# A change to a kernel

A Trainium2 kernel in raw Bass for eight cores. Each change is traced through the code before it is run; then its result is given, and at the end why.

## The inputs

From the reference program:

~~~python
D_MODEL = 1024
BATCH = 8
SEQ = 2048
DEPTH = 2
CTX_LEN = 256
GRID_W = 64
INNER = D_MODEL
HEAD_DIM = 64
A_WIDTH = INNER // 2
B_WIDTH = INNER - A_WIDTH
B_HEADS = B_WIDTH // HEAD_DIM
B_KV_HEADS = B_HEADS // 4
KV_WIDTH = B_KV_HEADS * HEAD_DIM
CONV_WIDTH = 31
Q_BLOCK = 128
ROPE_THETA = 10000.0
C_WIDTH = INNER // 2
C_GROUPS = 4
C_GROUP_DIM = C_WIDTH // C_GROUPS
D_WIDTH = INNER - C_WIDTH
D_HEADS = D_WIDTH // HEAD_DIM
NA_ROWS = 8
NA_COLS = 16
EPS = 1e-6
NEG_INF = -1e30
N_AB = (DEPTH + 1) // 2
N_CD = DEPTH // 2
AB_Q_OFF = 2 * A_WIDTH
AB_K_OFF = AB_Q_OFF + B_WIDTH
AB_V_OFF = AB_K_OFF + KV_WIDTH
AB_Z_OFF = AB_V_OFF + KV_WIDTH
AB_IN = AB_Z_OFF + INNER
CD_Q_OFF = C_WIDTH
CD_K_OFF = CD_Q_OFF + D_WIDTH
CD_V_OFF = CD_K_OFF + D_WIDTH
CD_Z_OFF = CD_V_OFF + D_WIDTH
CD_IN = CD_Z_OFF + INNER
def setup_inputs(seed: int = 0) -> dict:
    key = jax.random.key(seed)
    ks = iter(jax.random.split(key, 32))
    nrm = lambda shape, s: jax.random.normal(next(ks), shape, jnp.float32) * s
    gain = lambda shape: 1.0 + nrm(shape, 0.05)
    return {
        "x": nrm((BATCH, SEQ, D_MODEL), 1.0),
        "c": nrm((BATCH, D_MODEL), 1.0),
        "ctx": nrm((BATCH, CTX_LEN, D_MODEL), 1.0),
        "c_ctx": nrm((D_MODEL,), 1.0),
        "ab_w_ada": nrm((N_AB, D_MODEL, 3 * D_MODEL), 0.5 * D_MODEL ** -0.5),
        "ab_b_ada": nrm((N_AB, 3 * D_MODEL), 0.01),
        "ab_norm_g": gain((N_AB, D_MODEL)),
        "ab_w_in": nrm((N_AB, D_MODEL, AB_IN), D_MODEL ** -0.5),
        "ab_conv_w": nrm((N_AB, CONV_WIDTH, A_WIDTH), CONV_WIDTH ** -0.5),
        "ab_conv_b": nrm((N_AB, A_WIDTH), 0.01),
        "ab_ln_g": gain((N_AB, A_WIDTH)),
        "ab_ln_b": nrm((N_AB, A_WIDTH), 0.01),
        "ab_q_norm_g": gain((N_AB, HEAD_DIM)),
        "ab_k_norm_g": gain((N_AB, HEAD_DIM)),
        "ab_w_out": nrm((N_AB, INNER, D_MODEL), INNER ** -0.5),
        "cd_w_ada": nrm((N_CD, D_MODEL, 3 * D_MODEL), 0.5 * D_MODEL ** -0.5),
        "cd_b_ada": nrm((N_CD, 3 * D_MODEL), 0.01),
        "cd_norm_g": gain((N_CD, D_MODEL)),
        "cd_w_in": nrm((N_CD, D_MODEL, CD_IN), D_MODEL ** -0.5),
        "cd_w_fourier": nrm((N_CD, C_GROUPS, C_GROUP_DIM, C_GROUP_DIM), C_GROUP_DIM ** -0.5),
        "cd_rpb": nrm((N_CD, D_HEADS, 2 * NA_ROWS - 1, 2 * NA_COLS - 1), 0.1),
        "cd_w_out": nrm((N_CD, INNER, D_MODEL), INNER ** -0.5),
        "final_norm_g": gain((D_MODEL,)),
    }
~~~

## The kernel

This version passes the check below. Parts that the changes do not touch are left out, as marked.

~~~python
import numpy as np
from contextlib import ExitStack
import ml_dtypes
import concourse.bass as bass
import concourse.mybir as mybir
from concourse.bass_utils import run_bass_kernel_spmd
F32 = mybir.dt.float32
BF16 = mybir.dt.bfloat16
AF = mybir.ActivationFunctionType
ALU = mybir.AluOpType
AX = mybir.AxisListType
D = 1024
S = 2048
LC = 256
T = S + LC
NT = 18
NTL = 16
KC = 8
# ... lines 19 to 22 left out
BLOCKS = [(0, 512), (512, 512), (1024, 512), (1536, 512), (2048, 256)]
# ... lines 24 to 31 left out
    def alloc(self, free_shape, dtype):
        n = int(np.prod(free_shape))
        sz = 4 if dtype == F32 else 2
        self.off = (self.off + 63) // 64 * 64
        nb = n * sz
        assert self.off + nb <= self.n, (self.off, nb, self.n)
        v = self.t[:, self.off // 2:(self.off + nb) // 2]
        self.off += nb
        if dtype == F32:
            v = v.bitcast(F32)
        if len(free_shape) == 2:
            v = v.rearrange("p (a b) -> p a b", a=free_shape[0])
        elif len(free_shape) == 3:
            v = v.rearrange("p (a b c) -> p a b c", a=free_shape[0], b=free_shape[1])
        return v
class Own:
    def __init__(self, sem):
        self.sem = sem
# ... lines 50 to 54 left out
V_CB, V_LNG, V_LNB = 48, 52, 56
V_GQ, V_GK = 92, 94
NV = 96
# ... lines 58 to 94 left out
def build():
    nc = bass.Bass("TRN2", target_bir_lowering=False)
    stack = ExitStack()
    def din(name, shape, dt=F32):
        return nc.dram_tensor(name, list(shape), dt, kind="ExternalInput").ap()
    def sb(name, shape, dt):
        return stack.enter_context(nc.sbuf_tensor(name, list(shape), dt))
    def sem(name):
        return stack.enter_context(nc.semaphore(name))
# ... lines 104 to 112 left out
    w_ada_d = [din("w_ada0", [D, 3072]), din("w_ada1", [D, 3072])]
# ... lines 114 to 125 left out
    xs1 = nc.dram_tensor("xs1", [S, D], F32, kind="Internal").ap()
# ... lines 127 to 129 left out
    YT = sb("YT", [128, KC, T], BF16)
# ... lines 131 to 133 left out
    XTB = sb("XTB", [128, 2 * D], F32)
    XT = [XTB[:, 0:D], XTB[:, D:2 * D]]
    VT = sb("VT", [128, NV], F32)
# ... lines 137 to 139 left out
    identb = sb("identb", [128, 128], BF16)
# ... lines 141 to 148 left out
    RS = sb("RS", [128, NT], F32)
    SC32 = sb("SC32", [128, 16], F32)
    SCB = sb("SCB", [128, KC, 2], BF16)
# ... lines 152 to 155 left out
    AR = Arena(ARt, AR_BYTES)
    PSt = [stack.enter_context(nc.psum_tensor(f"PS{i}", [128, 1024], F32)) for i in range(4)]
    def bank(i):
        return PSt[i // 2][:, (i % 2) * 512:(i % 2 + 1) * 512]
    def bankb(i):
        return bank(i).bitcast(BF16)
# ... lines 162 to 174 left out
    def wload(pool, Wt, s, src, c0, n, d0=0):
        pool.dma_start(out=Wt[:, :, d0:d0 + n],
                       in_=src.rearrange("(k q) n -> q k n", q=128)[:, :, c0:c0 + n]).then_inc(s, 16)
# ... lines 178 to 183 left out
    VA0 = AR.alloc([NT, 192], BF16)
# ... lines 185 to 189 left out
    AR.off = a_qt
    ROWS32 = AR.alloc([3, D], F32)
    VL = AR.alloc([128], F32)
    AR.off = a_temps
    XEXTRA = [AR.alloc([D], F32), AR.alloc([D], F32)]
    AR.off = a_temps + 14 * 1024
    GBC = AR.alloc([D], F32)
    YTf = YT[:].rearrange("p c t -> p (c t)")
    SLOT = [YTf[:, 4096 * i:4096 * (i + 1)].rearrange("p (k n) -> p k n", k=KC) for i in range(4)]
    SCR = YTf[:, 16384:18432].rearrange("p (a b) -> p a b", a=16)
    S0X = YTf[:, 0:2048].bitcast(F32)
    A0X = YTf[:, 2048:4096].bitcast(F32)
    HB0 = [YTf[:, 12288:13312], YTf[:, 13312:14336]]
# ... lines 203 to 214 stand in the diff
    ar_pe, ar_b, ar_t, ar_st = sem("row_products"), sem("row_bias_landed"), sem("rows_done"), sem("rows_stored")
# ... lines 216 to 223 stand in the diff
            xt_at[ph, t] = xt_count[xslot(ph, t)]
    def xsrc(l, t):
        if l == 0:
# ... lines 227 to 238 stand in the diff
        if t > 0:
            act.wait_ge(nm_sq, t)
        act.activation(NJUNK[:], xn0(t), AF.Square, accum_out=SS[:, t:t + 1]).then_inc(nm_sq, 1)
    def act_ht(act, n, t):
        act.wait_ge(nm_tr, n + 1)
        bk = 5 if n < NT else 7
        act.activation(HT[:, :, t * 128:(t + 1) * 128], bankb(bk).rearrange("p (k q) -> p k q", k=KC), AF.Copy).then_inc(nm_ev, 1)
    def pool_rstd(pool, n, t):
        pool.wait_ge(nm_sq, n + 1)
        pool.tensor_scalar(MSQ[:, t:t + 1], SS[:, t:t + 1], 1.0 / D, EPS, op0=ALU.mult, op1=ALU.add).then_inc(nm_ms, 1)
        pool.wait_ge(nm_ms, n + 1)
        pool.tensor_tensor(RS[:, t:t + 1], MSQ[:, t:t + 1], NHB[:, 0:1], op=ALU.pow).then_inc(nm_rs, 1)
    def dve_modulate0(dve, t):
        dve.wait_ge(nm_rs, t + 1)
        if t == 0:
            dve.wait_ge(ad_s, 6)
            dve.wait_ge(ad_pe, 8)
        dve.scalar_tensor_tensor(xn0(t), xn0(t), RS[:, t:t + 1], A0[wsel(t)], op0=ALU.mult, op1=ALU.mult).then_inc(nm_t, 1)
        dve.wait_ge(nm_t, t + 1)
        if t >= 2:
            dve.wait_ge(nm_tr, t - 1)
        dve.tensor_tensor(HB0[t % 2], xn0(t), S0[wsel(t)], op=ALU.add).then_inc(nm_hb, 1)
    def pe_transpose0(pe, t):
        pe.wait_ge(nm_hb, t + 1)
# ... lines 263 to 266 left out
        m.then_inc(nm_tr, 1)
    def sp_setup(sp):
        sp.dma_start(out=ident32[:], in_=ident_d).then_inc(d_id, 16)
        sp.dma_start(out=VL[0:NV, :], in_=vecs).then_inc(d_vl, 16)
        sp.dma_start(out=ROWS32[0:1], in_=ada0_rows_d.rearrange("(o r) n -> o r n", o=1)).then_inc(d_rw, 16)
        for t in range(4):
            sp_x0(sp, t)
        sp.dma_start(out=MASK32[:], in_=mask32_d).then_inc(d_cw4, 16)
        sp.dma_start(out=W4T[:], in_=conv_w4_d).then_inc(d_cw4, 16)
    def pool_setup(pool):
        pool.memset(NHB[:], -0.5).then_inc(su_pool, 1)
        for i in range(4):
            pool.dma_start(out=SLOT[i], in_=w_ada_d[0].rearrange("(k q) n -> q k n", q=128)[:, :, i * 512:(i + 1) * 512]).then_inc(d_ss[i], 16)
# ... lines 280 to 282 left out
        for c0, c1 in ((0, 15), (2063, 2078), (2334, 2352)):
            pool.memset(GLB[:, :, c0:c1], 0.0).then_inc(cv_z, 1)
        pool.memset(VA0, 1.0).then_inc(cv_z, 1)
# ... lines 286 to 292 stand in the diff
        pe.wait_ge(d_id, 16)
        pe.wait_ge(d_vl, 16)
        pe.transpose(bank(0)[:, 0:NV], VL[0:NV, :], ident32[0:NV, 0:NV]).then_inc(su_pe, 1)
        pe.wait_ge(d_rw, 16)
# ... lines 297 to 301 left out
        for blk in range(4):
            row = ROWS32[0:1, blk // 2, (blk % 2) * 512:(blk % 2 + 1) * 512]
            for w in range(2):
# ... lines 305 to 309 left out
                for k in range(KC):
                    m = pe.matmul(bank(blk + 4 * w), SCR[:, w * 8 + k, :], SLOT[blk][:, k, :], start=False, stop=(k == KC - 1))
                m.then_inc(ad_pe, 1)
# ... lines 313 to 315 left out
    def dve_setup(dve):
# ... lines 317 to 324 left out
        dve.tensor_copy(identb[:], ident32[:]).then_inc(su_dve, 1)
        dve.wait_ge(su_pe, 1)
        dve.tensor_copy(VT[:], bank(0)[:, 0:NV]).then_inc(su_dve, 1)
        dve.wait_ge(su_act, 1)
        dve.tensor_copy(SCB[:, :, 0], SC32[:, 0:8])
        dve.tensor_copy(SCB[:, :, 1], SC32[:, 8:16]).then_inc(su_dve, 1)
        dve.tensor_copy(SCR, SC32[:, 0:16].unsqueeze(2).broadcast_to([128, 16, 128])).then_inc(su_dve, 1)
        def scale(w, half):
            dve.wait_ge(ad_pe, 5 + 2 * half + w)
            sl = slice(half * 512, (half + 1) * 512)
            dve.scalar_tensor_tensor(A0[w][:, sl], bank(2 + half + 4 * w), 1.0, GBC[:, sl], op0=ALU.add, op1=ALU.mult).then_inc(ad_a, 1)
# ... lines 336 to 341 left out
        scale(1, 1)
        for t in range(1, 4):
            dve_modulate0(dve, t)
    def act_setup(act):
        act.preload_act_table_set('silu_and_others')
        act.wait_ge(su_dve, 4)
        act.activation(SC32[:], VT[:, 0:16], AF.Silu).then_inc(su_act, 1)
        def shift(w, half):
            act.wait_ge(ad_pe, 1 + 2 * half + w)
# ... lines 351 to 354 left out
        for t in range(4):
            act_square0(act, t)
            if t == 1:
                shift(0, 0)
                shift(1, 0)
# ... lines 360 to 375 stand in the diff
        else:
            sp.wait_ge(ar_t, ROW_T[r - 1])
        sp.dma_start(out=BROW[0:2, :], in_=rows_b_d[r]).then_inc(ar_b, 16)
        if r in (4, 5):
            sp.dma_start(out=GROW[0:2, :], in_=rows_g_d[r - 4]).then_inc(ar_b, 16)
        sp.wait_ge(ar_t, ROW_T[r])
        sp.dma_start(out=ada_rows[:, r * 512:(r + 1) * 512], in_=ROWT[0:2, :]).then_inc(ar_st, 16)
# ... lines 383 to 394 stand in the diff
        dve.wait_ge(ar_b, ROW_B[r])
        if r > 0:
            dve.wait_ge(ar_st, 16 * r)
        dve.tensor_tensor(ROWT[0:2, :], bank(7)[0:2, :], BROW[0:2, :], op=ALU.add).then_inc(ar_t, 1)
        if r in (4, 5):
            dve.wait_ge(ar_t, ROW_T[r] - 1)
            dve.scalar_tensor_tensor(ROWT[0:2, :], ROWT[0:2, :], 1.0, GROW[0:2, :], op0=ALU.add, op1=ALU.mult).then_inc(ar_t, 1)
# ... lines 402 to 406 left out
    px_free, px_out, pv_pe, pv_act = sem("qk_psum_read"), sem("qk_ready"), sem("v_projected"), sem("v_copied")
    AR.off = a_temps
# ... lines 409 to 412 left out
    T1s = [AR.alloc([512], F32), AR.alloc([512], F32)]
    WKV = AR.alloc([KC, 256], BF16)
    AR.off = a_temps
# ... lines 416 to 423 stand in the diff
    SWAP = [i ^ 1 for i in range(32)]
    def pool_l0(pool):
# ... lines 426 to 434 stand in the diff
        wload(pool, W1, d_w1, w_in_d[1], 0, 512)
        pool.wait_ge(cv_x4[0], 1024)
# ... lines 437 to 451 stand in the diff
            cc, (c0, cn, blocks) = h // 2, HALVES[h % 2]
            if h >= 2:
                sp.wait_ge(cv_tap, 5 * (cc - 1) + (2 if h % 2 == 0 else 5))
            for sh in range(4):
                for g in range(4):
                    sp.dma_start(out=X4s[h % 2][32 * sh:32 * (sh + 1), g, 0:cn],
                                 in_=GLB[32 * g:32 * (g + 1), cc, c0 + sh:c0 + sh + cn]).then_inc(cv_x4[h % 2], 16)
    def pe_l0(pe):
# ... lines 460 to 465 left out
        for b, (b0, bn) in enumerate(BLOCKS):
            for cc in range(4):
                n = 4 * b + cc
                if cc == 0:
                    pe.wait_ge(nm_ev, min(4 * b + 4, NT))
# ... lines 471 to 475 left out
                for k in range(KC):
                    m = pe.matmul(bank(0)[:, 0:bn], W0[:, k, 512 + cc * 128:512 + (cc + 1) * 128], HT[:, k, b0:b0 + bn],
# ... lines 478 to 481 left out
                for k in range(KC):
                    m = pe.matmul(bank(1)[:, 0:bn], W0[:, k, cc * 128:(cc + 1) * 128], HT[:, k, b0:b0 + bn],
                                  start=(k == 0), stop=(k == KC - 1))
# ... lines 485 to 490 stand in the diff
                q = 5 * b + i
                if b == 0 and i == 1:
                    pe.wait_ge(d_w1, w1_at['q0'])
                if q >= 3:
                    pe.wait_ge(px_free, q - 2)
                for k in range(KC):
                    w = WKV[:, k, 0:128] if i == 0 else W1[:, k, (i - 1) * 128:i * 128]
                    m = pe.matmul(bank(2 + q % 3)[:, 0:bn], w, HT[:, k, b0:b0 + bn], start=(k == 0), stop=(k == KC - 1))
                m.then_inc(px_pe, 1)
                if i >= 1:
# ... lines 501 to 515 stand in the diff
            act.wait_ge(px_pe, q + 1)
            if q >= 2:
                act.wait_ge(px_ms, q - 1)
            act.activation(SQs[q % 2][:, 0:n], bank(2 + q % 3)[:, 0:n], AF.Square).then_inc(px_sq, 1)
        def rstd(q):
# ... lines 521 to 524 left out
            act.activation(RRs[q % 2][:, 0:n], bank(6)[:, 0:n], AF.Ln, bias=EPSC[:]).then_inc(px_ln, 1)
            act.wait_ge(px_ln, q + 1)
            act.activation(RRs[q % 2][:, 0:n], RRs[q % 2][:, 0:n], AF.Exp, scale=-0.5).then_inc(px_r, 1)
        for b, (b0, bn) in enumerate(BLOCKS):
            act.preload_act_table_set('sigmoid_and_others')
            for cc in range(4):
                n = 4 * b + cc
                act.wait_ge(cv_ag, n + 1)
                if n >= 2:
# ... lines 534 to 541 stand in the diff
            for i in range(5):
                squares(5 * b + i)
                if i >= 1:
# ... lines 545 to 549 left out
            act.activation(VA0[:, b0 // 128:b0 // 128 + nt].rearrange("p t (c d) -> p t c d", d=64)[:, :, 0:3:2, :],
                           bank(7)[:, 0:bn].rearrange("p (t c d) -> p t c d", t=nt, c=2), AF.Copy).then_inc(pv_act, 1)
            rstd(5 * b + 4)
    def dve_l0(dve):
        dve.wait_ge(cv_z, 3)
        def rotate(q):
            b, i = q // 5, q % 5
            b0, bn = BLOCKS[b]
# ... lines 558 to 561 left out
            k = o_dve(dve.scalar_tensor_tensor(T1, X, VT[:, g:g + 1], COS[:, b0:b0 + bn], op0=ALU.mult, op1=ALU.mult))
            dve.wait_ge(o_dve.sem, k)
            dve.scalar_tensor_tensor(XS, XS, VT[:, g + 1:g + 2], SIN[:, b0:b0 + bn], op0=ALU.mult, op1=ALU.mult).then_inc(px_free, 1)
            dve.wait_ge(px_free, q + 1)
            k = o_dve(dve.tensor_tensor(T1, T1, XS, op=ALU.add))
            dve.wait_ge(o_dve.sem, k)
            dve.wait_ge(px_r, q + 1)
            out = KT[:, b0:b0 + bn] if i == 0 else QT[:, i - 1, b0:b0 + bn]
            dve.tensor_tensor(out, T1, RRs[q % 2][:, 0:bn], op=ALU.mult).then_inc(px_out, 1)
            dve.wait_ge(px_out, q + 1)
        for b, (b0, bn) in enumerate(BLOCKS):
            pos = 15 + b0 if b0 < S else 2078
            for cc in range(4):
                n = 4 * b + cc
                if 4 * b + 4 + cc < NT:
                    dve_modulate0(dve, 4 * b + 4 + cc)
# ... lines 578 to 590 stand in the diff
    at_s, at_e, at_v, at_d, at_r, at_y = (sem("scores_done"), sem("exp_done"), sem("values_done"), sem("denominators"), sem("recips"),
                                          sem("y_written"))
    AR.off = 0
    PTs = [AR.alloc([2, 512], BF16) for _ in range(3)]
    DEN = AR.alloc([512], F32)
    UNITS = []
    for b in range(4):
        UNITS += [(b, 0), (b, 1), (4, b), (b, 2), (b, 3)]
    STEPS0 = []
    for u, (b, p) in enumerate(UNITS):
        keys = list(range(NT)) if b < 4 else [16, 17]
# ... lines 602 to 607 stand in the diff
            q0, qn = BLOCKS[b]
            if n == 0:
                pe.wait_ge(px_out, 25)
                pe.wait_ge(cv_glu, 20)
                pe.wait_ge(pv_act, 5)
                pe.wait_ge(nm_ev, NT)
# ... lines 614 to 619 left out
        def values(n):
            u, b, p, kt, first, last = STEPS0[n]
            q0, qn = BLOCKS[b]
            pe.wait_ge(at_e, n + 1)
            if first and u >= 2:
                pe.wait_ge(at_y, u - 1)
            for h in range(2):
                pe.matmul(bank(4 + u % 2)[64 * h:64 * (h + 1), 0:qn], VA0[:, kt, 128 * h:128 * h + 64], PTs[n % 3][:, h, 0:qn],
                          start=first, stop=last)
            if first and u >= 1:
                pe.wait_ge(at_d, u)
            for h in range(2):
                m = pe.matmul(bank(6)[64 * h:64 * (h + 1), 0:qn], VA0[:, kt, 64:128], PTs[n % 3][:, h, 0:qn],
                              start=first, stop=last)
            m.then_inc(at_v, 1)
        def taps(i, r):
            cc, hf, b = TAPJOBS[i]
# ... lines 637 to 640 left out
            if r == 0:
                pe.wait_ge(cv_x4[hf], 256 * (cc + 1))
# ... lines 643 to 659 left out
    def act_attn(act):
        act.preload_act_table_set('natural_log_exp_and_others')
        for n, (u, b, p, kt, first, last) in enumerate(STEPS0):
# ... lines 663 to 666 left out
            act.activation(PTs[n % 3][:, :, 0:qn], PSt[n % 2][:, :].rearrange("p (a n) -> p a n", a=2)[:, :, 0:qn],
                           AF.Exp, scale=0.125).then_inc(at_e, 1)
    def dve_attn(dve):
        def divide(u):
            b, p = UNITS[u]
            q0, qn = BLOCKS[b]
            dve.wait_ge(at_v, unit_end[u])
            if u > 0:
                dve.wait_ge(at_y, u)
# ... lines 676 to 679 left out
            dve.tensor_tensor(YT[:, 4 + p, q0:q0 + qn], bank(4 + u % 2)[:, 0:qn], DEN[:, 0:qn], op=ALU.mult).then_inc(at_y, 1)
        def tap_out(i):
            cc, hf, b = TAPJOBS[i]
            b0, bn = BLOCKS[b]
            dve.wait_ge(cv_tap, i + 1)
            dve.tensor_scalar(YT[:, cc, b0:b0 + bn], bank(7)[:, 0:bn], VT[:, V_CB + cc:V_CB + cc + 1], None, op0=ALU.add).then_inc(cv_out, 1)
        ends = {n: u for u, n in unit_end.items()}
        for n in range(1, len(STEPS0) + 1):
            if n in ends:
                divide(ends[n])
            if n - 1 in tap_at:
                tap_out(tap_at[n - 1])
    ln_sq, ln_mean, ln_var, ln_m2, ln_mn = sem("ln_squares"), sem("ln_mean"), sem("ln_meansq"), sem("ln_m2"), sem("ln_mn")
    ln_ve, ln_lg, ln_r = sem("ln_var"), sem("ln_log"), sem("ln_rstd")
    lz_pe, lz_act, lp_c, lp_t, lp_si, lp_y, lb_y = (sem("lz_projected"), sem("lz_silu"), sem("ln_centred"), sem("ln_scaled"), sem("ln_silu"),
                                                    sem("ln_out"), sem("attn_gated"))
# ... lines 696 to 702 stand in the diff
    LT1 = [AR.alloc([512], F32), AR.alloc([512], F32)]
    HB1a = AR.alloc([D], BF16)
    LSQa = AR.alloc([4, 512], BF16)
    assert AR.off <= a_glu
    AR.off = a_glu
    WO = AR.alloc([KC, D], BF16)
    M2 = AR.alloc([512], F32)
    assert AR.off <= a_temps
    AR.off = a_temps
# ... lines 712 to 718 stand in the diff
        sp.wait_ge(cv_tap, 20)
        sp.wait_ge(ar_st, 128)
        for w in range(2):
# ... lines 722 to 735 stand in the diff
        for t in range(NT):
            if t == 16:
                pool.wait_ge(lz_pe, 40)
                wload(pool, W0, d_fz, w_in_d[1], 2048, 512, 512)
                wload(pool, W0, d_w0, w_in_d[1], 1536, 512)
            pool_rstd(pool, NT + t, t)
    def pe_out0(pe):
        def stats(b):
            b0, bn = BLOCKS[b]
            if b > 0:
                pe.wait_ge(ln_mn, b)
            else:
                pe.wait_ge(at_e, len(STEPS0))
                pe.wait_ge(cv_out, 20)
            for cc in range(4):
                m = pe.matmul(bank(0)[:, 0:bn], ONESM[:], YT[:, cc, b0:b0 + bn], start=(cc == 0), stop=(cc == 3))
            m.then_inc(ln_mean, 1)
            pe.wait_ge(ln_sq, b + 1)
            if b > 0:
                pe.wait_ge(ln_ve, b)
            for cc in range(4):
                m = pe.matmul(bank(1)[:, 0:bn], ONESM[:], LSQ[b % 2][:, cc, 0:bn], start=(cc == 0), stop=(cc == 3))
# ... lines 758 to 764 stand in the diff
                m = pe.matmul(bank(2 + u % 2)[:, 0:bn], W0[:, k, c * 128:(c + 1) * 128], HT[:, k, b0:b0 + bn],
                              start=(k == 0), stop=(k == KC - 1))
            m.then_inc(lz_pe, 1)
        def project(t):
            b = t // 4
            if t == 4 * b:
                pe.wait_ge(lp_y, 4 * (b + 1))
                pe.wait_ge(lb_y, 4 * (b + 1))
            if t == 0:
                pe.wait_ge(d_wo, 16)
                pe.wait_ge(at_y, len(UNITS))
            for half in range(2):
# ... lines 777 to 779 left out
                for k in range(KC):
                    m = pe.matmul(bank(4 + u % 3), YT[:, k, t * 128:(t + 1) * 128], WO[:, k, half * 512:(half + 1) * 512],
                                  start=(k == 0), stop=(k == KC - 1))
                m.then_inc(lo_pe, 1)
        def turn(t):
# ... lines 785 to 810 stand in the diff
            if b >= 2:
                act.wait_ge(ln_var, b - 1)
            for cc in range(4):
                i = act.activation(LSQ[b % 2][:, cc, 0:bn], YT[:, cc, b0:b0 + bn], AF.Square)
            i.then_inc(ln_sq, 1)
        def stats(b):
            b0, bn = BLOCKS[b]
            act.wait_ge(ln_mean, b + 1)
            if b >= 1:
                act.wait_ge(ln_ve, b)
            act.activation(M2[:, 0:bn], bank(0)[:, 0:bn], AF.Square).then_inc(ln_m2, 1)
            if b >= 2:
                act.wait_ge(lp_y, 4 * (b - 1))
            act.activation(MNs[b % 2][:, 0:bn], bank(0)[:, 0:bn], AF.Copy).then_inc(ln_mn, 1)
            act.preload_act_table_set('natural_log_exp_and_others')
            act.wait_ge(ln_ve, b + 1)
            act.activation(VEs[b % 2][:, 0:bn], VEs[b % 2][:, 0:bn], AF.Ln).then_inc(ln_lg, 1)
            act.wait_ge(ln_lg, b + 1)
# ... lines 829 to 848 stand in the diff
            act.activation(NJUNK[:], LXN[t % 2], AF.Square, accum_out=SS[:, t:t + 1]).then_inc(nm_sq, 1)
        act.wait_ge(cv_out, 20)
        squares(0)
        stats(0)
        for b in range(5):
# ... lines 854 to 875 stand in the diff
            dve.wait_ge(ln_var, b + 1)
            dve.wait_ge(ln_m2, b + 1)
            if b >= 2:
                dve.wait_ge(lp_y, 4 * (b - 1))
            dve.scalar_tensor_tensor(VEs[b % 2][:, 0:bn], bank(1)[:, 0:bn], EPS, M2[:, 0:bn], op0=ALU.add, op1=ALU.subtract).then_inc(ln_ve, 1)
        def centre(b, c):
            b0, bn = BLOCKS[b]
            w = 4 * b + c
            if w >= 2:
                dve.wait_ge(lp_y, w - 1)
            if c == 0:
                dve.wait_ge(ln_mn, b + 1)
                dve.wait_ge(ln_r, b + 1)
            dve.tensor_tensor(LT1[w % 2][:, 0:bn], YT[:, c, b0:b0 + bn], MNs[b % 2][:, 0:bn], op=ALU.subtract).then_inc(lp_c, 1)
            dve.wait_ge(lp_c, w + 1)
            dve.tensor_tensor(LT1[w % 2][:, 0:bn], LT1[w % 2][:, 0:bn], VEs[b % 2][:, 0:bn], op=ALU.mult).then_inc(lp_t, 1)
# ... lines 892 to 905 stand in the diff
                dve.wait_ge(d_st[t % 2], 16 * min(t // 2, 8))
            for half in range(2):
                u = 2 * t + half
                sl = slice(half * 512, (half + 1) * 512)
# ... lines 910 to 944 stand in the diff
        modulate1(17)
    d_fg = sem("fg_landed")
# ... lines 947 to 949 left out
    XN = [AR.alloc([D], F32) for _ in range(4)]
    OTMP = AR.alloc([D], F32)
    FG = AR.alloc([D], F32)
    OJUNK = AR.alloc([D], BF16)
    XT3 = [XT[0], XT[1], AR.alloc([D], F32)]
    def sp_out1(sp):
        sp.dma_start(out=FG, in_=fg_d.partition_broadcast(128)).then_inc(d_fg, 16)
        def xload(t):
            if t >= 3:
                sp.wait_ge(po_xn, 2 * (t - 2))
            sp.dma_start(out=XT3[t % 3], in_=xsrc(1, t)).then_inc(d_x[t % 3], 16)
        def store(t):
            sp.wait_ge(po_y, t + 1)
            sp.dma_start(out=out_d[t * 128:(t + 1) * 128, :], in_=XN[t % 4]).then_inc(d_st[t % 4], 16)
# ... lines 964 to 971 left out
        for i in range(4):
            sp.wait_ge(d_st[i], st_before(NTL, i))
    def st_before(t, i):
        return 16 * ((8 if i < 2 else 0) + len([u for u in range(t) if u % 4 == i]))
    def pool_out1(pool):
        for t in range(NTL):
            pool.wait_ge(po_ms, t + 1)
            pool.tensor_tensor(RS[:, t:t + 1], MSQ[:, t:t + 1], NHB[:, 0:1], op=ALU.pow).then_inc(po_rs, 1)
# ... lines 980 to 990 left out
    def dve_out1(dve):
        def tail(t):
            dve.wait_ge(po_sq, t + 1)
            dve.tensor_scalar(MSQ[:, t:t + 1], SS[:, t:t + 1], 1.0 / D, EPS, op0=ALU.mult, op1=ALU.add).then_inc(po_ms, 1)
# ... lines 995 to 997 left out
            dve.scalar_tensor_tensor(XN[t % 4], XN[t % 4], RS[:, t:t + 1], FG, op0=ALU.mult, op1=ALU.mult).then_inc(po_y, 1)
        dve.wait_ge(d_g1, 16)
        for t in range(NTL):
            dve.wait_ge(d_x[t % 3], xt_at['out1', t])
            if t >= 4:
                dve.wait_ge(d_st[t % 4], st_before(t, t % 4))
            for half in range(2):
                u = 2 * t + half
                sl = slice(half * 512, (half + 1) * 512)
                dve.wait_ge(po_pe, u + 1)
                dve.tensor_tensor(OTMP[:, sl], bank(2 * (t % 2) + half), GATE[:, 0, sl], op=ALU.mult).then_inc(po_t, 1)
                dve.wait_ge(po_t, u + 1)
                dve.tensor_tensor(XN[t % 4][:, sl], OTMP[:, sl], XT3[t % 3][:, sl], op=ALU.add).then_inc(po_xn, 1)
# ... lines 1011 to 1050 left out
        sp.dma_start(out=GATE[:, 0, :], in_=ada_rows[0, 3072:4096].partition_broadcast(128)).then_inc(d_g1, 16)
        sp.dma_start(out=TAB, in_=dft_d.rearrange("p (a l n) -> p a l n", a=4, l=4)).then_inc(d_tab, 16)
        sp.dma_start(out=SGN[0:2], in_=sgn_d.rearrange("p (a n) -> p a n", a=2)).then_inc(d_tab, 16)
        sp.dma_start(out=FN, in_=nyq_d).then_inc(d_tab, 16)
# ... lines 1055 to 1131 left out
    def act_four(act):
# ... lines 1133 to 1135 left out
        act.activation(MIXN, bank(1), AF.Copy, scale=-1.0).then_inc(fg_act, 1)
# ... lines 1137 to 1144 left out
        def silu(n):
# ... lines 1146 to 1149 left out
            act.activation(SZF[g % 2][:, b * 512:(b + 1) * 512], bank(6 + n % 2), AF.Silu).then_inc(fz_act, 1)
# ... lines 1151 to 1166 left out
    def dve_four(dve):
        for a, c0 in ((0, 2047), (1, 1023)):
            dve.tensor_copy(HTR[:, :, a, :], HT[:, :, c0:c0 - 512:-1]).then_inc(ff_rev, 1)
        for lt in range(4):
            FC, FL = FCs[lt % 2], FLs[lt % 2]
            b0 = 4 * (lt % 2)
            if lt >= 2:
                dve.wait_ge(ff_l2, 4 * (lt - 1))
            for i in range(2):
                dve.wait_ge(ff_act, 2 * lt + i + 1)
                dve.wait_ge(ff_pe, 4 * lt + 2 + i + 1)
                dve.tensor_tensor(FL[:, 2 * i, :], FC[:, i, :], bank(b0 + 1 + i), op=ALU.add).then_inc(ff_l1, 1)
                dve.tensor_tensor(FL[:, 2 * i + 1, :], FC[:, i, :], bank(b0 + 1 + i), op=ALU.subtract).then_inc(ff_l1, 1)
            dve.wait_ge(ff_l1, 4 * lt + 4)
            dve.tensor_tensor(FO[:, 0, lt, :], FL[:, 0, :], FL[:, 2, :], op=ALU.add).then_inc(ff_l2, 1)
            dve.tensor_tensor(FO[:, 1, lt, :], FL[:, 0, :], FL[:, 2, :], op=ALU.subtract).then_inc(ff_l2, 1)
            dve.tensor_tensor(FO[:, 2, lt, :], FL[:, 1, :], FL[:, 3, :], op=ALU.add).then_inc(ff_l2, 1)
            dve.tensor_tensor(FO[:, 3, lt, :], FL[:, 1, :], FL[:, 3, :], op=ALU.subtract).then_inc(ff_l2, 1)
        def gate(v):
            g, par = v // 2, v % 2
            SZ = SZF[g % 2]
            dve.wait_ge(fw_pe, 2 * v + 1)
            dve.wait_ge(fz_act, 4 * (g + 1))
            dve.tensor_tensor(YT[:, g, par:1024:2], bank(4), SZ[:, par:1024:2], op=ALU.mult).then_inc(fy, 1)
            hi, lo = (2046, 1022) if par == 0 else (2047, 1023)
            dve.wait_ge(fw_pe, 2 * v + 2)
            dve.tensor_tensor(YT[:, g, hi:lo:-2], bank(5), SZ[:, hi:lo:-2], op=ALU.mult).then_inc(fy, 1)
# ... lines 1194 to 1247 left out
    def na_weights(pool, hg):
        Wn, c0 = W_of(hg)
# ... lines 1250 to 1252 left out
    def pool_na(pool):
        def bias(hg):
# ... lines 1255 to 1261 left out
        pool.wait_ge(nv_pe, NT)
# ... lines 1263 to 1271 left out
    def pe_na(pe):
# ... lines 1273 to 1282 left out
        def fill(f):
            kind, hg, b = FILLS[f]
            Wn, c0 = W_of(hg)
# ... lines 1286 to 1314 left out
        def values(n):
            hg, G, p, pack = STEPS[n]
            u = 4 * hg + G
            if p == 0 and u > 0:
                pe.wait_ge(no_a, u)
                pe.wait_ge(no_d, u)
            if p >= 2:
                pe.wait_ge(ne_m, biased[n])
            else:
                pe.wait_ge(ne_a, n + 1)
            for c, (j, i0, ni, s0, o) in enumerate(pack):
                q0 = (i0 - 4 * G) * 128
                last = p == LASTP and c == len(pack) - 1
                for h in range(2):
                    m = pe.matmul(bank(4 + h)[:, q0:q0 + ni * 128], VA[:, j, hg, 64 * h:64 * h + 128], PT[n % 3][:, h, o * 128:(o + ni) * 128],
                                  start=(p == 0), stop=last, skip_group_check=True)
            m.then_inc(np_pe, 1)
# ... lines 1332 to 1342 left out
    def act_na(act):
# ... lines 1344 to 1352 left out
        def from_fill(f):
# ... lines 1354 to 1360 left out
            elif kind == 'z':
# ... lines 1362 to 1364 left out
                act.activation(NTH, bank(6 + f % 2), AF.Tanh, scale=0.5).then_inc(nt_a, 1)
# ... lines 1366 to 1389 left out
    def dve_na(dve):
# ... lines 1391 to 1396 left out
        def from_fill(f):
            kind, hg, b = FILLS[f]
            t0, tn = BLOCKS[b]
            if kind == 'q':
# ... lines 1401 to 1403 left out
                dve.tensor_scalar(QBs[hg % 2][:, t0:t0 + tn], bank(6 + f % 2)[:, 0:tn], 0.125, None, op0=ALU.mult).then_inc(nq_d, 1)
            elif kind == 'z':
# ... lines 1406 to 1408 left out
                dve.scalar_tensor_tensor(NSZ[(nth_of(f) - 1) % 2], NTH, 1.0, bank(6 + f % 2), op0=ALU.add, op1=ALU.mult).then_inc(nz_d, 1)
# ... lines 1410 to 1418 left out
        def finish(u):
# ... lines 1420 to 1422 left out
            dve.tensor_tensor(NSZ[u % 2], NSZ[u % 2], ND, op=ALU.mult).then_inc(no_g, 1)
            dve.wait_ge(no_g, u + 1)
            dve.tensor_tensor(YT[:, 4 + hg, G * 512:(G + 1) * 512], NO, NSZ[u % 2], op=ALU.mult).then_inc(no_n, 1)
# ... lines 1426 to 1505 left out
def _consts():
# ... lines 1507 to 1521 left out
    for trig in range(2):
        for par in range(2):
            k = 2 * np.arange(512)[None, :] + par
            ph = ((l * k) % S).astype(np.float64) * (2 * np.pi / S)
# ... lines 1526 to 1605 left out
~~~

## The check

Each version is built for the chip and then run in the instruction-level simulator with its race detector on. The run must end, and the outputs must be finite and agree with the reference within bounds. A version can fail by a data race, a semaphore race, a deadlock, NaN or inf, wrong values, a read of memory that it has not written, or a refusal by the build. The simulator fills memory that was never written with NaN and refuses most reads of bytes that still belong to an earlier tile.

## Change 1, to the kernel above

~~~diff
--- before.py
+++ after.py
@@ -203,12 +203,13 @@
     GROW = YTf[:, 14336:15360].bitcast(F32)
     ROWT = YTf[:, 16384:17408].bitcast(F32)
     BROW = YTf[:, 17408:18432].bitcast(F32)
+    XS2 = [YTf[:, 8192:10240].bitcast(F32), YTf[:, 10240:12288].bitcast(F32)]
     A0 = [GATE[:, 0, :], A0X]
     S0 = [GATE[:, 1, :], S0X]
     d_x = [sem(f"xt{i}_landed") for i in range(4)]
     d_st = [sem(f"store{i}") for i in range(4)]
     d_ss = [sem(f"shift_scale{i}_landed") for i in range(4)]
-    d_rw, d_ar = sem("rows32_landed"), [sem("ada_slot0_landed"), sem("ada_slot1_landed")]
+    d_rw, d_ar = sem("rows32_landed"), sem("ada_slot_landed")
     ad_pe, ad_s, ad_a, ad_g = sem("ada0_products"), sem("ada0_shift_out"), sem("ada0_scale_out"), sem("ada0_gain")
     nm_sq, nm_ms, nm_rs, nm_t, nm_hb = sem("norm_squares"), sem("norm_meansq"), sem("norm_rstd"), sem("norm_scaled"), sem("norm_h")
     nm_tr, nm_ev = sem("norm_transposed"), sem("ht_written")
@@ -216,8 +217,8 @@
     xt_at, xt_count = {}, [0, 0, 0, 0]
     def xslot(ph, t):
         if ph == 'norm0':
-            return t if t < 4 else t % 2
-        return t % 2 if ph == 'out0' else t % 3
+            return t % 4
+        return t % 4 if ph == 'out0' else t % 3
     for ph, n in (('norm0', NT), ('out0', NT), ('out1', NTL)):
         for t in range(n):
             xt_count[xslot(ph, t)] += 16
@@ -227,12 +228,16 @@
             return x[t * 128:(t + 1) * 128, :] if t < NTL else ctx[(t - NTL) * 128:(t - NTL + 1) * 128, :]
         return xs1[t * 128:(t + 1) * 128, :]
     def xn0(t):
-        return XEXTRA[t - 2] if t in (2, 3) else XT[t % 2]
+        if t % 4 < 2:
+            return XT[t % 4]
+        return XEXTRA[t - 2] if t < 4 else XS2[t % 4 - 2]
     def wsel(t):
         return 0 if t < NTL else 1
     def sp_x0(sp, t):
-        if t >= 4:
-            sp.wait_ge(nm_hb, t - 1 if t >= 6 else t - 3)
+        if t in (6, 7):
+            sp.wait_ge(ad_pe, 8)
+        elif t >= 4:
+            sp.wait_ge(nm_hb, t - 3)
         sp.dma_start(out=xn0(t), in_=xsrc(0, t)).then_inc(d_x[xslot('norm0', t)], 16)
     def act_square0(act, t):
         act.wait_ge(d_x[xslot('norm0', t)], xt_at['norm0', t])
@@ -286,7 +291,6 @@
         for t in range(4):
             pool_rstd(pool, t, t)
         pool_row_load(pool, 0)
-        pool_row_load(pool, 1)
         pool.dma_start(out=CCSC[:], in_=ccsc_d).then_inc(d_c16, 16)
         pool.dma_start(out=WC[:], in_=w_four_d.rearrange("g m e -> m g e")).then_inc(d_c16, 16)
     def pe_setup(pe):
@@ -360,16 +364,16 @@
         shift(0, 1)
         shift(1, 1)
         for t in range(4):
-            if t == 3:
-                act_square0(act, 4)
+            if t >= 2:
+                act_square0(act, t + 2)
             act_ht(act, t, t)
     def pool_row_load(pool, r):
         if r < 2:
             pool.wait_ge(ad_pe, 8)
         else:
-            pool.wait_ge(ar_pe, r - 1)
+            pool.wait_ge(ar_pe, r)
         l, c0 = (0, 2048 + 512 * r) if r < 2 else (1, 512 * (r - 2))
-        pool.dma_start(out=SLOT[1 + r % 2], in_=w_ada_d[l].rearrange("(k q) n -> q k n", q=128)[:, :, c0:c0 + 512]).then_inc(d_ar[r % 2], 16)
+        pool.dma_start(out=SLOT[1], in_=w_ada_d[l].rearrange("(k q) n -> q k n", q=128)[:, :, c0:c0 + 512]).then_inc(d_ar, 16)
     def sp_row(sp, r):
         if r == 0:
             sp.wait_ge(ad_pe, 8)
@@ -383,12 +387,12 @@
     ROW_T = [1, 2, 3, 4, 6, 8, 9, 10]
     ROW_B = [16, 32, 48, 64, 96, 128, 144, 160]
     def pe_row(pe, r):
-        pe.wait_ge(d_ar[r % 2], 16 * (r // 2 + 1))
+        pe.wait_ge(d_ar, 16 * (r + 1))
         pe.wait_ge(pv_act, r // 2 + 1)
         if r >= 1:
             pe.wait_ge(ar_t, ROW_T[r - 1])
         for k in range(KC):
-            m = pe.matmul(bank(7)[0:2, :], SCB[:, k, :], SLOT[1 + r % 2][:, k, :], start=(k == 0), stop=(k == KC - 1))
+            m = pe.matmul(bank(7)[0:2, :], SCB[:, k, :], SLOT[1][:, k, :], start=(k == 0), stop=(k == KC - 1))
         m.then_inc(ar_pe, 1)
     def dve_row(dve, r):
         dve.wait_ge(ar_pe, r + 1)
@@ -416,8 +420,6 @@
     X4s = [AR.alloc([4, 1324], BF16), AR.alloc([4, 1324], BF16)]
     HALVES = [(0, 1052, [0, 1]), (1024, 1323, [2, 3, 4])]
     TAPJOBS = [(cc, hf, b) for cc in range(4) for hf in range(2) for b in HALVES[hf][2]]
-    tap_part = {24 + 2 * (4 * i + r): (i, r) for i in range(len(TAPJOBS)) for r in range(4)}
-    tap_at = {n: i for n, (i, r) in tap_part.items() if r == 3}
     WQ = XTB[:].bitcast(BF16).rearrange("p (a c) -> p a c", c=32)
     W4 = W4T[:]
     OUTB = [(0, 512), (512, 512), (1024, 512), (1536, 512), (2063, 256)]
@@ -426,9 +428,10 @@
         for b in range(4):
             for t in range(KB[b + 1][0], KB[b + 1][0] + KB[b + 1][1]):
                 pool_rstd(pool, t, t)
-            if b < 3:
-                pool_row_load(pool, 2 * b + 2)
-                pool_row_load(pool, 2 * b + 3)
+            if b >= 1:
+                pool_row_load(pool, 2 * b - 1)
+                pool_row_load(pool, 2 * b)
+        pool_row_load(pool, 7)
         pool.wait_ge(cv_av, 20)
         wload(pool, W0, d_w0, w_in_d[0], 1792, 1024)
         pool.wait_ge(px_pe, 25)
@@ -437,15 +440,17 @@
         pool.wait_ge(cv_x4[1], 1024)
         pool.dma_start(out=WO, in_=w_out_d[0].rearrange("(k q) n -> q k n", q=128)).then_inc(d_wo, 16)
     def sp_l0(sp):
-        sp_x0(sp, 4)
-        sp_x0(sp, 5)
         sp.dma_start(out=COS, in_=rope_d[0]).then_inc(d_rope, 16)
         sp.dma_start(out=SIN, in_=rope_d[1]).then_inc(d_rope, 16)
-        for b in range(4):
-            for t in range(4 * b + 6, min(4 * b + 10, NT)):
-                sp_x0(sp, t)
-            sp_row(sp, 2 * b)
-            sp_row(sp, 2 * b + 1)
+        for t in range(4, 8):
+            sp_x0(sp, t)
+        for b in range(5):
+            for cc in range(4):
+                t = 4 * b + 8 + cc
+                if t < NT:
+                    sp_x0(sp, t)
+                if b >= 1 and cc in (1, 3):
+                    sp_row(sp, 2 * b - 2 + cc // 2)
         sp.wait_ge(cv_glu, 20)
         sp.wait_ge(px_out, 25)
         for h in range(8):
@@ -485,6 +490,8 @@
                 m.then_inc(cv_av, 1)
                 if 4 * b + 4 + cc < NT:
                     pe_transpose0(pe, 4 * b + 4 + cc)
+                if b >= 1 and cc in (0, 3):
+                    pe_row(pe, 2 * b - 2 + cc // 3)
             if b == 0:
                 pe.wait_ge(d_kv, 16)
             for i in range(5):
@@ -501,15 +508,13 @@
                     meansq(q - 1)
             if b > 0:
                 pe.wait_ge(ar_t, ROW_T[2 * b - 1])
+                pe.wait_ge(pv_act, b)
             for j in range(bn // 128):
                 for k in range(KC):
                     m = pe.matmul(bank(7)[:, j * 128:(j + 1) * 128], HT[:, k, b0 + j * 128:b0 + (j + 1) * 128], WKV[:, k, 128:256],
                                   start=(k == 0), stop=(k == KC - 1))
             m.then_inc(pv_pe, 1)
             meansq(5 * b + 4)
-            if b < 4:
-                pe_row(pe, 2 * b)
-                pe_row(pe, 2 * b + 1)
     def act_l0(act):
         def squares(q):
             n = BLOCKS[q // 5][1]
@@ -534,8 +539,8 @@
                     act.wait_ge(cv_glu, n - 1)
                 act.activation(SIGs[n % 2][:, 0:bn], bank(0)[:, 0:bn], AF.Sigmoid).then_inc(cv_sg, 1)
                 t = 4 * b + 4 + cc
-                if t + 1 < NT:
-                    act_square0(act, t + 1)
+                if t + 2 < NT:
+                    act_square0(act, t + 2)
                 if t < NT:
                     act_ht(act, t, t)
             act.preload_act_table_set('natural_log_exp_and_others')
@@ -578,13 +583,12 @@
                 dve.wait_ge(cv_sg, n + 1)
                 dve.wait_ge(cv_av, n + 1)
                 dve.tensor_tensor(GLB[:, cc, pos:pos + bn], bank(1)[:, 0:bn], SIGs[n % 2][:, 0:bn], op=ALU.mult).then_inc(cv_glu, 1)
+                if b >= 1 and cc in (0, 3):
+                    dve_row(dve, 2 * b - 2 + cc // 3)
             if b == 0:
                 dve.wait_ge(d_rope, 32)
             for i in range(5):
                 rotate(5 * b + i)
-            if b < 4:
-                dve_row(dve, 2 * b)
-                dve_row(dve, 2 * b + 1)
         dve.wait_ge(d_cw4, 32)
         dve.tensor_tensor(WQ, MASK32[:].unsqueeze(1).broadcast_to([128, 128, 32]), W4.unsqueeze(2).broadcast_to([128, 128, 32]),
                           op=ALU.mult).then_inc(cv_wq, 1)
@@ -602,6 +606,15 @@
         for kt in keys:
             STEPS0.append((u, b, p, kt, kt == keys[0], kt == keys[-1]))
     unit_end = {st[0]: n + 1 for n, st in enumerate(STEPS0)}
+    tap_part, step = {}, 20
+    for i in range(len(TAPJOBS)):
+        for r in range(4):
+            tap_part[step] = (i, r)
+            step += 3
+        done = step - 3
+        step = max([step] + [e + 7 for e in unit_end.values() if done - 4 <= e <= done + 1])
+    tap_at = {n: i for n, (i, r) in tap_part.items() if r == 3}
+    assert max(tap_part) < len(STEPS0) - 4
     def pe_attn(pe):
         def scores(n):
             u, b, p, kt, first, last = STEPS0[n]
@@ -696,7 +709,9 @@
     lo_pe, lo_t, lo_x, d_bc = sem("l0_out_projected"), sem("l0_out_gated"), sem("l0_out_xn"), sem("ada_broadcast")
     AR.off = 0
     LXN = [AR.alloc([D], F32), AR.alloc([D], F32)]
-    LSZ = [AR.alloc([4, 512], F32), AR.alloc([4, 512], F32)]
+    LSZ = [AR.alloc([512], F32), AR.alloc([512], F32)]
+    XB = [XT[0], XT[1], AR.alloc([D], F32), AR.alloc([D], F32)]
+    HB1c = AR.alloc([D], BF16)
     BSZ = [AR.alloc([512], F32), AR.alloc([512], F32)]
     VEs = [AR.alloc([512], F32), AR.alloc([512], F32)]
     MNs = [AR.alloc([512], F32), AR.alloc([512], F32)]
@@ -712,7 +727,7 @@
     A1 = AR.alloc([2, D], F32)
     S1 = AR.alloc([2, D], F32)
     LSQ = [LSQa, AR.alloc([4, 512], BF16)]
-    HB1 = [HB1a, AR.alloc([D], BF16)]
+    HB1 = [HB1a, AR.alloc([D], BF16), HB1c]
     AR.off = 0
     d_wo, d_fz, d_g1 = sem("w_out0_landed"), sem("four_z_weights_landed"), sem("gate1_landed")
     def sp_out0(sp):
@@ -722,14 +737,21 @@
             sp.dma_start(out=S1[:, w, :], in_=ada_rows[w, 1024:2048].partition_broadcast(128)).then_inc(d_bc, 16)
             sp.dma_start(out=A1[:, w, :], in_=ada_rows[w, 2048:3072].partition_broadcast(128)).then_inc(d_bc, 16)
             sp.dma_start(out=GATE[:, w, :], in_=ada_rows[w, 0:1024].partition_broadcast(128)).then_inc(d_bc, 16)
-        for t in range(NT):
-            if t >= 2:
-                sp.wait_ge(nm_hb, NT + t - 1)
-            sp.dma_start(out=XT[t % 2], in_=xsrc(0, t)).then_inc(d_x[t % 2], 16)
-            if 1 <= t <= NTL:
-                u = t - 1
-                sp.wait_ge(lo_x, 2 * (u + 1))
-                sp.dma_start(out=xs1[u * 128:(u + 1) * 128, :], in_=LXN[u % 2]).then_inc(d_st[u % 2], 16)
+        def load(t):
+            if t >= 4:
+                sp.wait_ge(nm_hb, NT + t - 3)
+            sp.dma_start(out=XB[t % 4], in_=xsrc(0, t)).then_inc(d_x[t % 4], 16)
+        load(0)
+        load(1)
+        sp.wait_ge(at_y, len(UNITS))
+        load(2)
+        load(3)
+        for t in range(NTL):
+            sp.wait_ge(lo_x, 2 * (t + 1))
+            sp.dma_start(out=xs1[t * 128:(t + 1) * 128, :], in_=LXN[t % 2]).then_inc(d_st[t % 2], 16)
+            if 3 <= t < NT - 1:
+                load(t + 1)
+        load(17)
         sp.wait_ge(d_st[0], 16 * 8)
         sp.wait_ge(d_st[1], 16 * 8)
     def pool_out0(pool):
@@ -758,7 +780,7 @@
             m.then_inc(ln_var, 1)
         def gate(b, c):
             b0, bn = BLOCKS[b]
-            u = 8 * b + c
+            u = 8 * b + 2 * (c % 4) + c // 4
             if u >= 2:
                 pe.wait_ge(lz_act, u - 1)
             for k in range(KC):
@@ -785,26 +807,26 @@
             pe.wait_ge(nm_hb, NT + t + 1)
             pe.wait_ge(nm_ev, NT + t)
             for k in range(KC):
-                m = pe.transpose(bankb(7)[:, k * 128:(k + 1) * 128], HB1[t % 2][:, k * 128:(k + 1) * 128], identb[:])
+                m = pe.transpose(bankb(7)[:, k * 128:(k + 1) * 128], HB1[t % 3][:, k * 128:(k + 1) * 128], identb[:])
             m.then_inc(nm_tr, 1)
         stats(0)
         pe.wait_ge(d_w0, w0_at['z0'])
         for b in range(5):
             for j in range(4):
-                gate(b, 2 * j)
-                gate(b, 2 * j + 1)
+                gate(b, j)
+                gate(b, 4 + j)
                 t = 4 * (b - 1) + j
-                if t >= 2:
-                    turn(t - 2)
+                if t >= 3:
+                    turn(t - 3)
                 if t >= 0:
                     project(t)
-            if b + 1 < 5:
-                stats(b + 1)
+                if j == 1 and b + 1 < 5:
+                    stats(b + 1)
         for t in (16, 17):
-            turn(t - 2)
+            turn(t - 3)
             project(t)
-        turn(16)
-        turn(17)
+        for t in (15, 16, 17):
+            turn(t)
     def act_out0(act):
         def squares(b):
             b0, bn = BLOCKS[b]
@@ -829,20 +851,17 @@
             act.activation(VEs[b % 2][:, 0:bn], VEs[b % 2][:, 0:bn], AF.Exp, scale=-0.5).then_inc(ln_r, 1)
         def gate(b, c):
             b0, bn = BLOCKS[b]
-            u = 8 * b + c
-            act.wait_ge(lz_pe, u + 1)
-            if c < 4:
-                if b >= 2:
-                    act.wait_ge(lp_y, 4 * (b - 2) + c + 1)
-                act.activation(LSZ[b % 2][:, c, 0:bn], bank(2 + u % 2)[:, 0:bn], AF.Silu).then_inc(lz_act, 1)
-            else:
-                w = 4 * b + c - 4
-                if w >= 2:
-                    act.wait_ge(lb_y, w - 1)
-                act.activation(BSZ[w % 2][:, 0:bn], bank(2 + u % 2)[:, 0:bn], AF.Silu).then_inc(lz_act, 1)
-                act.wait_ge(lp_t, w + 1)
-                act.activation(LT1[w % 2][:, 0:bn], LT1[w % 2][:, 0:bn], AF.Silu, scale=VT[:, V_LNG + c - 4:V_LNG + c - 3],
-                               bias=VT[:, V_LNB + c - 4:V_LNB + c - 3]).then_inc(lp_si, 1)
+            w = 4 * b + c
+            act.wait_ge(lz_pe, 2 * w + 1)
+            if w >= 2:
+                act.wait_ge(lp_y, w - 1)
+                act.wait_ge(lb_y, w - 1)
+            act.activation(LSZ[w % 2][:, 0:bn], bank(2)[:, 0:bn], AF.Silu).then_inc(lz_act, 1)
+            act.wait_ge(lp_t, w + 1)
+            act.activation(LT1[w % 2][:, 0:bn], LT1[w % 2][:, 0:bn], AF.Silu, scale=VT[:, V_LNG + c:V_LNG + c + 1],
+                           bias=VT[:, V_LNB + c:V_LNB + c + 1]).then_inc(lp_si, 1)
+            act.wait_ge(lz_pe, 2 * w + 2)
+            act.activation(BSZ[w % 2][:, 0:bn], bank(3)[:, 0:bn], AF.Silu).then_inc(lz_act, 1)
         def square1(t):
             act.wait_ge(lo_x, 2 * (t + 1))
             act.wait_ge(nm_sq, NT + t)
@@ -854,22 +873,21 @@
             act.preload_act_table_set('silu_and_others')
             for j in range(4):
                 t = 4 * (b - 1) + j
-                gate(b, 2 * j)
+                gate(b, j)
+                if j == 0 and b + 1 < 5:
+                    squares(b + 1)
                 if t >= 1:
                     square1(t - 1)
-                gate(b, 2 * j + 1)
-                if j == 1 and b + 1 < 5:
-                    squares(b + 1)
-                if t >= 2:
-                    act_ht(act, NT + t - 2, t - 2)
-            if b + 1 < 5:
-                stats(b + 1)
+                if t >= 3:
+                    act_ht(act, NT + t - 3, t - 3)
+                if j == 3 and b + 1 < 5:
+                    stats(b + 1)
         for t in (16, 17):
             square1(t - 1)
-            act_ht(act, NT + t - 2, t - 2)
+            act_ht(act, NT + t - 3, t - 3)
         square1(17)
-        act_ht(act, NT + 16, 16)
-        act_ht(act, NT + 17, 17)
+        for t in (15, 16, 17):
+            act_ht(act, NT + t, t)
     def dve_out0(dve):
         def stats(b):
             b0, bn = BLOCKS[b]
@@ -892,14 +910,12 @@
         def gate(b, c):
             b0, bn = BLOCKS[b]
             w = 4 * b + c
-            dve.wait_ge(lz_act, 8 * b + 4 + c + 1)
+            dve.wait_ge(lz_act, 2 * w + 2)
             dve.tensor_tensor(YT[:, 4 + c, b0:b0 + bn], YT[:, 4 + c, b0:b0 + bn], BSZ[w % 2][:, 0:bn], op=ALU.mult).then_inc(lb_y, 1)
             dve.wait_ge(lp_si, w + 1)
-            dve.tensor_tensor(YT[:, c, b0:b0 + bn], LT1[w % 2][:, 0:bn], LSZ[b % 2][:, c, 0:bn], op=ALU.mult).then_inc(lp_y, 1)
-            if c + 2 < 4:
-                centre(b, c + 2)
+            dve.tensor_tensor(YT[:, c, b0:b0 + bn], LT1[w % 2][:, 0:bn], LSZ[w % 2][:, 0:bn], op=ALU.mult).then_inc(lp_y, 1)
         def residual(t):
-            dve.wait_ge(d_x[t % 2], xt_at['out0', t])
+            dve.wait_ge(d_x[t % 4], xt_at['out0', t])
             if t >= 2:
                 dve.wait_ge(nm_t, NT + t - 1)
                 dve.wait_ge(nm_sq, NT + t - 1)
@@ -910,35 +926,33 @@
                 dve.wait_ge(lo_pe, u + 1)
                 dve.tensor_tensor(LXN[t % 2][:, sl], bank(4 + u % 3), GATE[:, wsel(t), sl], op=ALU.mult).then_inc(lo_t, 1)
                 dve.wait_ge(lo_t, u + 1)
-                dve.tensor_tensor(LXN[t % 2][:, sl], LXN[t % 2][:, sl], XT[t % 2][:, sl], op=ALU.add).then_inc(lo_x, 1)
+                dve.tensor_tensor(LXN[t % 2][:, sl], LXN[t % 2][:, sl], XB[t % 4][:, sl], op=ALU.add).then_inc(lo_x, 1)
         def modulate1(t):
             dve.wait_ge(nm_rs, NT + t + 1)
             dve.wait_ge(lo_x, 2 * t + 2)
-            dve.scalar_tensor_tensor(XT[t % 2], LXN[t % 2], RS[:, t:t + 1], A1[:, wsel(t), :], op0=ALU.mult, op1=ALU.mult).then_inc(nm_t, 1)
+            dve.scalar_tensor_tensor(XB[t % 4], LXN[t % 2], RS[:, t:t + 1], A1[:, wsel(t), :], op0=ALU.mult, op1=ALU.mult).then_inc(nm_t, 1)
             dve.wait_ge(nm_t, NT + t + 1)
-            if t >= 2:
-                dve.wait_ge(nm_tr, NT + t - 1)
-            dve.tensor_tensor(HB1[t % 2], XT[t % 2], S1[:, wsel(t), :], op=ALU.add).then_inc(nm_hb, 1)
+            if t >= 3:
+                dve.wait_ge(nm_tr, NT + t - 2)
+            dve.tensor_tensor(HB1[t % 3], XB[t % 4], S1[:, wsel(t), :], op=ALU.add).then_inc(nm_hb, 1)
         dve.wait_ge(at_y, len(UNITS))
         dve.wait_ge(d_bc, 96)
         stats(0)
+        centre(0, 0)
         for b in range(5):
-            centre(b, 0)
-            centre(b, 1)
             for j in range(4):
                 t = 4 * (b - 1) + j
-                if j == 2:
-                    gate(b, 0)
-                    gate(b, 1)
-                if j == 3:
-                    gate(b, 2)
-                    gate(b, 3)
+                if j < 3:
+                    centre(b, j + 1)
+                gate(b, j)
                 if t >= 0:
                     residual(t)
+                if j == 2 and b + 1 < 5:
+                    stats(b + 1)
                 if t >= 1:
                     modulate1(t - 1)
-            if b + 1 < 5:
-                stats(b + 1)
+                if j == 3 and b + 1 < 5:
+                    centre(b + 1, 0)
         for t in (16, 17):
             residual(t)
             modulate1(t - 1)
~~~

### Trace

1. Hunks, in order.
 - XS2 is placed over YTf columns 8192 to 12288, and d_ar becomes one semaphore.
 - xslot, xn0 and sp_x0 go to four x slots; tiles 6 and 7 wait on ad_pe, the others on nm_hb.
 - pool_setup loads row 0 only.
 - act_setup squares run two tiles ahead.
 - pool_row_load and pe_row use SLOT[1] alone.
 - The tap schedule moves and gets new spacing.
 - pool_l0 and sp_l0 are reordered.
 - pe_l0 and dve_l0 put rows inside the cc loop of b >= 1; the bank 7 V projection gains a pv_act wait.
 - act_l0 squares run ahead by two.
 - Out0 gets new LSZ, XB and HB1c, four x slots, three HB1 buffers, and a per-chunk gate order on SP, PE, ACT and DVE.

2. XS2 bytes. SLOT[2] is YTf[8192:12288], and XS2 splits exactly that into two spans of 2048 bf16, each 1024 F32. Does a load of tile 6 hit weights still being read? `sp.wait_ge(ad_pe, 8)` puts all eight setup products first, and no row uses SLOT[2] any more. HB0 begins at 12288. No overlap.

3. d_x counts. Tiles 2 and 6 share d_x[2]. Could tile 6's increments meet ACT's wait for tile 2? SP issues 6 after 5, which waits nm_hb 2. `dve_modulate0` at t=0 waits `ad_s, 6`. ACT's printed shift(0, 1) and shift(1, 1) follow its squares of tiles 2 and 3. The body of shift is left out, so whether 6 needs those two shifts cannot be confirmed; the printed order makes it likely.

4. Row loads through one slot. `pool_row_load(1)` still waits only `ad_pe, 8`, yet it overwrites SLOT[1] holding row 0. Is anything between it and pe_row(0)? On the pool at b=1, pool_rstd of tile 11 comes first (taking KB[2] as tiles 8 to 11, its definition being left out), waiting nm_sq 12. ACT issues square 11 at n=5 (t = 9, t + 2 = 11), after `act.wait_ge(cv_ag, n + 1)` = 6. PE issues that sixth gate product at b=1, cc=1, after pe_row(0) at cc=0. The Trainium skill's TensorE page states that matmuls start and complete in program order, so row 0 has been read by then. Rows 2 onward wait `ar_pe, r`. The overwrite is ordered by this longer chain.

5. Waits of pe_row(0) at b=1, cc=0: d_ar 16 (loaded in setup) and pv_act 1 (ACT at the end of b=0). Bank 7 is then free of the V copy. It runs and gives ar_pe 1. It needs nothing of a later block.

6. DVE at b=1 by hand. dve_setup modulates tiles 0 to 3, and b=0 modulates 4 to 7, so nm_hb is 8. At b=1, cc=0 `dve_modulate0(dve, 4 * b + 4 + cc)` is tile 8, giving nm_hb 9. The GLB product follows, then `if b >= 1 and cc in (0, 3): dve_row(dve, 2 * b - 2 + cc // 3)`, which is dve_row(0). It waits `ar_pe` 1 (step 5) and `dve.wait_ge(ar_b, ROW_B[r])` = 16. Tile 9 is modulated only at cc=1, behind this wait on the same queue.

7. SP up to the increment of ar_b. The order is COS, SIN, x tiles 4 to 7, then at b=0 tiles 8 to 11. Their waits:
 - tile 8 needs nm_hb 5, tile 9 needs 6, tile 10 needs 7 and tile 11 needs 8.
 - All are met by the end of DVE's b=0.
 At b=1, cc=0, t = 12 needs nm_hb 9, which tile 8 supplies. At cc=1, t = 4 + 8 + 1 = 13, and `sp_x0` runs before the row: `sp.wait_ge(nm_hb, t - 3)` is nm_hb >= 10. Only after it does `if b >= 1 and cc in (1, 3): sp_row(sp, 2 * b - 2 + cc // 2)` call sp_row(0), the first to increment ar_b.

8. Does this close a cycle? DVE in dve_row(0) waits for ar_b 16. Its only increments are in sp_row, and sp_row(0) is behind SP's wait for nm_hb 10. The tenth nm_hb increment comes from dve_modulate0 of tile 9, behind dve_row(0) on DVE. Could another instruction raise nm_hb? Before the out0 phase only dve_modulate0 does, with one increment per tile. Could ar_b already stand at 16? It starts at zero, and both its increments are in sp_row. SP and DVE therefore wait on each other on every schedule. The removed SP order put no such tile in front of row 0: there tiles 6 to 9 preceded it, and DVE took the row after b=0's cc loop.

9. Is the tile 13 wait avoidable by slot choice? 13 % 4 = 1 selects XT[1], still holding tile 9, so the wait matches the reuse. No branch skips it, since only tiles 6 and 7 take the ad_pe path. The cycle stands.

10. Knock-on. PE reaches b=1, cc=1 and `pe_transpose0` of tile 9, which waits nm_hb 10 and stalls. The pool and ACT stop soon after. The core never reaches attention.

11. Out0 storage. The low arena sums to LXN 8192 + LSZ 4096 + XB 8192 + HB1c 2048 + BSZ, VEs, MNs and LT1 16384 + HB1a 2048 + LSQa 4096 = 45056 bytes. The old total was 47104, so the assert against a_glu still holds. XB[2] and XB[3] are loaded after `sp.wait_ge(at_y, len(UNITS))`, and XT loads follow cv_tap 20, when WQ is no longer read.

12. Out0 order. gate(b, c) on PE now uses u = 8b + 2(c % 4) + c // 4, so A chunks go to bank 2 and B chunks to bank 3. ACT reads 2w + 1 on bank 2 and 2w + 2 on bank 3, which agrees. HB1[t % 3] is rewritten after nm_tr NT + t - 2, which is the transpose of t - 3. These counts fit.

13. Ranking. The cycle of steps 6 to 8 is met early in layer 0 and does not depend on timing. The hidden point of step 3 is only a possible semaphore race. The forecast is a deadlock: DVE held on ar_b 16 and SP held on nm_hb 10.

Verdict before the run: it deadlocks (chance of passing: 3 in 100).

### Result

The version deadlocked.

~~~text
DeadlockException: Deadlock detected!
simulate(): machine quiescent with 5 timeline(s) still parked — deadlock:
  Core 0: DVE waits for SP, SP waits for DVE.
  Core 0: DVE is stuck at I-10212 (EventSemaphore, just before kernel.py:402): row_bias_landed (Sem140) is 0 and must be >= 16. SP I-78 (DMACopy, kernel.py:382) would add 16, but comes 3 instructions after I-75, where SP is stuck; 9 more instructions would add to it.
  Core 0: SP is stuck at I-75 (EventSemaphore, just before kernel.py:241): norm_h (Sem136) is 9 and must be >= 10. DVE I-10218 (TensorTensor, kernel.py:265) would add 1, but comes 6 instructions after I-10212, where DVE is stuck; 26 more instructions would add to it.
  Core 0: ACT is stuck at I-7937 (EventSemaphore, just before kernel.py:250): norm_transposed (Sem137) is 9 and must be >= 10. PE I-802 (Matmult, kernel.py:271) would add 1, but comes 9 instructions after I-793, where PE is stuck; 26 more instructions would add to it.
  Core 0: PL is stuck at I-12148 (EventSemaphore, just before kernel.py:376): row_products (Sem139) is 1 and must be >= 2. PE I-869 (Matmult, kernel.py:395) would add 1, but comes 76 instructions after I-793, where PE is stuck; 6 more instructions would add to it.
  Core 0: PE is stuck at I-793 (EventSemaphore, just before kernel.py:271): norm_h (Sem136) is 9 and must be >= 10. DVE I-10218 (TensorTensor, kernel.py:265) would add 1, but comes 6 instructions after I-10212, where DVE is stuck; 26 more instructions would add to it.
~~~

## Trying a fix

Steps 6 to 8 already found it. DVE stands at 0 of 16 on `row_bias_landed`, ahead of tile 9; SP stands at 9 of 10 on `norm_h`, ahead of row 0. The fault is `cc in (1, 3)`. Each even row must come between x loads 4b+8 and 4b+9, as DVE places it.

~~~diff
--- before.py
+++ after.py
@@ -450,6 +450,6 @@
                 if t < NT:
                     sp_x0(sp, t)
-                if b >= 1 and cc in (1, 3):
-                    sp_row(sp, 2 * b - 2 + cc // 2)
+                if b >= 1 and cc in (0, 3):
+                    sp_row(sp, 2 * b - 2 + cc // 3)
         sp.wait_ge(cv_glu, 20)
         sp.wait_ge(px_out, 25)
~~~

The row on SP at cc=0 now follows a load that needs nm_hb 4b+5, which DVE supplies before that row. At cc=3 the load needs 4b+8, again supplied before the row. All eight rows remain, so ar_b still ends at 160 and ar_st at 128. What the deadlock hid is the risk: the moved taps with left-out waits, and the out0 reordering. Its printed waits close no cycle when recounted. Chance of passing: 80 in 100.

The patched version passed the check.

The run confirms that moving the even rows on SP removes the deadlock, in the simulator and not on a chip. It cures the fault and asks for no order that DVE did not already keep: DVE ran row 0 before it modulated tile 9. "Each even row must come between x loads 4b+8 and 4b+9" is too strong. Of the even rows, only rows 0 and 2 have a later x load to precede, and neither has to follow load 4b+8. No run tested the slot, tap or out0 hunks alone.

## Why change 1 failed

The rule comes from the code: an engine stops at its own wait, so two engines hang when the increment that each waits for stands behind the other's wait. Before the change, the last x load ahead of row 0 was tile 9, which needed only tile 7 modulated, and DVE did that before the row. These are the program's own semaphore waits, so a chip would hang too (not run).

The trace in hindsight. The forecast was right, by the reported cause. Steps 6 to 8 decided it, and step 10's stall of PE, ACT and Pool matches the message.

Step 1's "the others on nm_hb" is false for tiles 0 to 3, which wait on neither semaphore. Its "per-chunk gate order on SP" is also false: SP's out0 hunk changes x loads and stores, and the gates are on PE, ACT and DVE. Neither slip touches the cycle.

Step 3 left a possible race on the semaphore shared by tiles 2 and 6, because the body of shift is left out. The patched version keeps those lines and ran with no race reported, which settles it in the simulator only. Step 4 rested on the left-out KB definition and cv_ag increment; Pool standing at row_products 1 against 2 agrees with its chain. The byte totals of step 11 recount correctly, and the patched version also ran through the buffer and wait counts of step 12.

To carry over. When per-row work moves inside a tile loop on two queues, run each trip on both. Check that no wait ahead of the producer's increment, a buffer-reuse wait included, needs a count that the consumer gives only after waiting for that increment.
